# A change to a kernel

A Trainium2 kernel in raw Bass. Each change is traced through the code before it is run; then its result is given, and at the end why.

## The inputs

From the reference program:

~~~python
D_MODEL = 1024
BATCH = 1
SEQ = 256
DEPTH = 2
GRID_W = 64
HEAD_DIM = 64
ATTN_HEADS = 8
ATTN_KV_HEADS = 2
ATTN_WIDTH = ATTN_HEADS * HEAD_DIM
KV_WIDTH = ATTN_KV_HEADS * HEAD_DIM
HY_HEADS = 4
HY_WIDTH = HY_HEADS * HEAD_DIM
HY_ORDER = 2
FN_GROUPS = 4
FN_WIDTH = FN_GROUPS * HEAD_DIM
D_MIX = ATTN_WIDTH + HY_WIDTH + FN_WIDTH
HY_PROJ = (HY_ORDER + 1) * HY_WIDTH
IN_COLS = ATTN_WIDTH + 2 * KV_WIDTH + HY_PROJ + FN_WIDTH
Q_BLOCK = 128
ROPE_THETA = 10000.0
SHORT_CONV = 3
HY_BANDS = 8
HY_POS_FEATS = 1 + 2 * HY_BANDS
HY_FILTER_WIDTH = 64
HY_FILTERS = HY_ORDER * 2 * HY_WIDTH
HY_FAST_DECAY_PCT = 0.3
HY_SLOW_DECAY_PCT = 1.5
HY_DECAY_TARGET = 1e-2
PEER_KEYS = 128
PEER_EXPERTS = PEER_KEYS * PEER_KEYS
PEER_HEADS = 8
PEER_DK = 256
PEER_TOPK = 16
PEER_TOKEN_BLOCK = 128
EPS = 1e-6
kernel_name = 'hybrid_attn_hyena_fnet_peer_encoder'
_drawn_inputs = setup_inputs
def setup_inputs(seed: int = 0) -> dict:
    key = jax.random.key(seed)
    ks = jax.random.split(key, 32)
    def nrm(k, shape, scale):
        return jax.random.normal(k, shape, jnp.float32) * scale
    def gain(k, shape):
        return 1.0 + 0.02 * jax.random.normal(k, shape, jnp.float32)
    return {
        'x': nrm(ks[0], (BATCH, SEQ, D_MODEL), 1.0),
        'norm1_g': gain(ks[1], (DEPTH, D_MODEL)),
        'w_in': nrm(ks[2], (DEPTH, D_MODEL, IN_COLS), D_MODEL ** -0.5),
        'q_norm_g': gain(ks[3], (DEPTH, HEAD_DIM)),
        'k_norm_g': gain(ks[4], (DEPTH, HEAD_DIM)),
        'hy_conv_w': nrm(ks[5], (DEPTH, SHORT_CONV, HY_PROJ), SHORT_CONV ** -0.5),
        'hy_conv_b': nrm(ks[6], (DEPTH, HY_PROJ), 0.02),
        'hy_w1': nrm(ks[7], (DEPTH, HY_POS_FEATS, HY_FILTER_WIDTH), HY_POS_FEATS ** -0.5),
        'hy_b1': nrm(ks[8], (DEPTH, HY_FILTER_WIDTH), 0.02),
        'hy_freq1': gain(ks[9], (DEPTH, HY_FILTER_WIDTH)),
        'hy_w2': nrm(ks[10], (DEPTH, HY_FILTER_WIDTH, HY_FILTER_WIDTH), HY_FILTER_WIDTH ** -0.5),
        'hy_b2': nrm(ks[11], (DEPTH, HY_FILTER_WIDTH), 0.02),
        'hy_freq2': gain(ks[12], (DEPTH, HY_FILTER_WIDTH)),
        'hy_w3': nrm(ks[13], (DEPTH, HY_FILTER_WIDTH, HY_FILTERS), HY_FILTER_WIDTH ** -0.5),
        'hy_bias': nrm(ks[14], (DEPTH, HY_ORDER, HY_WIDTH), 0.1),
        'fn_w': nrm(ks[15], (DEPTH, FN_GROUPS, HEAD_DIM, HEAD_DIM), HEAD_DIM ** -0.5),
        'fn_b': nrm(ks[16], (DEPTH, FN_WIDTH), 0.02),
        'mix_norm_g': gain(ks[17], (DEPTH, D_MIX)),
        'w_out': nrm(ks[18], (DEPTH, D_MIX, D_MODEL), D_MIX ** -0.5),
        'norm2_g': gain(ks[19], (DEPTH, D_MODEL)),
        'peer_w_query': nrm(ks[20], (DEPTH, D_MODEL, PEER_HEADS * PEER_DK), D_MODEL ** -0.5),
        'peer_sub_keys': nrm(ks[21], (DEPTH, 2, PEER_HEADS, PEER_KEYS, PEER_DK // 2), (PEER_DK // 2) ** -0.5),
        'peer_u': nrm(ks[22], (DEPTH, PEER_EXPERTS, D_MODEL), D_MODEL ** -0.5),
        'peer_v': nrm(ks[23], (DEPTH, PEER_EXPERTS, D_MODEL), PEER_HEADS ** -0.5),
        'final_g': gain(ks[24], (D_MODEL,)),
    }
def setup_inputs(seed=0):
    import zlib
    import numpy as np
    out = dict(_drawn_inputs(seed))
    spreads = {}
    factors = {'hy_freq2': 2.676, 'final_g': 2.815}
    for name, (base, spread) in spreads.items():
        noise = np.random.default_rng([zlib.crc32(name.encode()), seed]).standard_normal(out[name].shape)
        drawn = base * np.exp(spread * noise) if base else spread * noise
        out[name] = __import__('jax').numpy.asarray(drawn.astype(out[name].dtype))
    for name, factor in factors.items():
        out[name] = (out[name] * factor).astype(out[name].dtype)
    return out
~~~

## The kernel

This version passes the check below. Parts that the changes do not touch are left out, as marked.

~~~python
from contextlib import ExitStack
import concourse.bass as bass
from concourse import mybir
ALU = mybir.AluOpType
ACT = mybir.ActivationFunctionType
AX = mybir.AxisListType
F32 = mybir.dt.float32
F32R = mybir.dt.float32r
U32 = mybir.dt.uint32
P = 128
DEPTH = 2
SEQ = 256
D = 1024
TB = SEQ // P
# ... lines 15 to 73 left out
        self.sem, self.per_layer = sem, per_layer
def at(signal, layer, count):
    return signal.sem, layer * signal.per_layer + count
def hybrid_encoder(nc, x_in, w_proj, sub_keys, tab_u, tab_v, pvec, pmat, gain_qk, kconst, cfilter,
                   cdft, final_g, out):
    with ExitStack() as ctx:
        def sb(name, shape, dt=F32):
            return ctx.enter_context(nc.sbuf_tensor(name, shape, dt))
        def sig(name, per_layer):
            return Signal(ctx.enter_context(nc.semaphore(name)), per_layer)
        work = sb("work", [P, P, SEQ])
# ... lines 85 to 172 left out
        mixed_sq = area(MIXED_SQ, 2048).rearrange("p (k t) -> p k t", k=8)
        query_t = area(QUERY_T, HP * SEQ).rearrange("p (k t) -> p k t", k=HP)
        subk = area(SUBKEYS, HP * KEYS).rearrange("p (k n) -> p k n", k=HP)
        scores = area(SCORES, TB * HP * KEYS).rearrange("p (b k n) -> p b k n", b=TB, k=HP)
        cand = area(CAND, PH * TOPK * TOPK).rearrange("p (h a b) -> p h a b", h=PH, a=TOPK)
        v_top = onef[:, 0:512].rearrange("p (b k n) -> p b k n", b=TB, k=HP)
        i_top = onef[:, 512:1024].bitcast(U32).rearrange("p (b k n) -> p b k n", b=TB, k=HP)
        i_topf = onef[:, 1024:1536].rearrange("p (b k n) -> p b k n", b=TB, k=HP)
        best = onef[:, 1536:1792].rearrange("p (b h n) -> p b h n", b=TB, h=PH)
        pos = onef[:, 1792:2048].bitcast(U32).rearrange("p (b n) -> p b n", b=TB)
        minus_j = chosenf[:, 0:SEQ]
        iota_ps = ps[:, 7, 0:P]
        posf = onef[:, 1792:2048].bitcast(U32)
        place_u = onef[:, 0:512].bitcast(U32).rearrange("p (s n) -> p s n", s=2)
        v_first = ps[:, 2, 0:256].rearrange("p (m n) -> p m n", n=TOPK)
        place_f = ps[:, 3, :].rearrange("p (s n) -> p s n", s=2)
        eq = ps[:, 4:8, :].rearrange("p k c -> p (k c)").rearrange("p (n r) -> p n r", r=TOPK)
        const_in = sig("const_in", 0)
        x_landed = [sig(f"x_landed{b}", 0) for b in range(TB)]
        table_kept = sig("table_kept", 0)
        pv_in = sig("pv_in", 16)
        mlp_in = sig("mlp_in", 32)
        params_in = sig("params_in", 16 * PARAM_PIECES)
        dft_in = sig("dft_in", 16 * DFT_PIECES)
        gqk_in = sig("gqk_in", 16)
        subk_in = sig("subk_in", 16)
        raw_in = [sig(f"raw_in{s}", 16 * TILES // 4) for s in range(4)]
        hi_done = sig("hi_done", 2 * TILES)
        lo_pool = sig("lo_pool", LO_POOL)
        lo_dve = sig("lo_dve", LO_DVE)
        half_used = sig("half_used", 2 * TILES)
        dve_step = sig("dve_step", 0)
        mlp_ready = sig("mlp_ready", 2)
        mlp_taken = sig("mlp_taken", 2)
        sine_arg = sig("sine_arg", 2)
        sine_done = sig("sine_done", 2)
# ... lines 209 to 215 stand in the diff
        f_root_done = sig("f_root_done", 1)
        f_scaled = sig("f_scaled", 1)
        spec_ready = sig("spec_ready", 4)
        part_done = sig("part_done", 4)
        spec_done = sig("spec_done", 1)
        rope_tab_done = sig("rope_tab_done", 1)
        sq_sum = sig("sq_sum", 4)
        mean_sq = sig("mean_sq", 6)
        inv_root = sig("inv_root", 6)
        xn_done = sig("xn_done", 2 * TB)
        xT_ready = sig("xT_ready", 8)
        h_hi = sig("h_hi", 16)
        h_lo = sig("h_lo", 16)
        fn_m_ready = sig("fn_m_ready", 1)
        fn_m_done = sig("fn_m_done", 1)
        chan_done = sig("chan_done", 4)
        qkv_done = sig("qkv_done", TB)
        qk_sq = sig("qk_sq", 4)
        conv_done = sig("conv_done", 3)
        fold_done = sig("fold_done", 2)
        zT_ready = sig("zT_ready", 2)
        zT_done = sig("zT_done", 2)
        u_spec_ready = sig("u_spec_ready", 2)
        y_spec_done = sig("y_spec_done", 2)
        y_ready = sig("y_ready", 2)
        bias_done = sig("bias_done", 2)
        hyena_done = sig("hyena_done", 2)
        fn1_ready = sig("fn1_ready", 2)
        fn1_done = sig("fn1_done", 2)
        fn2_ready = sig("fn2_ready", 1)
        fn2_done = sig("fn2_done", 1)
        qk_mean = sig("qk_mean", TB)
        qk_sqrt = sig("qk_sqrt", 1)
        qk_root = sig("qk_root", 1)
        rope_done = sig("rope_done", 2)
        sines_done = sig("sines_done", 2)
# ... lines 252 to 316 left out
        def _(sp):
# ... lines 318 to 361 left out
            for l in range(DEPTH):
# ... lines 363 to 372 left out
                for n, c in enumerate(OUT_ORDER):
# ... lines 374 to 434 left out
        def _(pe):
            mm, tr = nc.tensor.matmul, nc.tensor.transpose
            pe.wait_ge(const_in.sem, 16)
            for l in range(DEPTH):
# ... lines 439 to 450 left out
                    mm(ps[:, bank, 0:256], fm[0:64, PM["w2"]:PM["w2"] + P], f_h1[0:64, :],
                       start=True, stop=True).then_inc(mlp_ready.sem, 1)
                def filter_taps(m, banks):
                    pe.wait_ge(*at(params_in, m, 16 * PARAM_PIECES))
                    pe.wait_ge(*at(sine_done, m, 2))
                    for n in range(2):
                        for b in range(TB):
                            rows = slice(64 * b, 64 * (b + 1))
                            last = mm(ps[:, banks[b] + n, :], f_h2[rows, b * P:(b + 1) * P],
                                      fm[rows, PM["w3"] + n * 512:PM["w3"] + (n + 1) * 512], start=True, stop=True)
                            if n == 1:
                                last.then_inc(taps_ready.sem, 1)
                def filter_norm(m, bank):
                    pe.wait_ge(*at(filt_total, m, 1))
                    for n in range(4):
                        last = mm(ps[:, bank, n:n + 1], f_total[:, n * P:(n + 1) * P], ones[:, 0:1], start=True, stop=True)
                    last.then_inc(f_norm_ready.sem, 1)
                def filter_spectrum(n, bank):
                    m, src = ((hcos, f_sum), (hsin, f_dif))[n // 2]
                    mm(ps[:, bank, :], m[:, n % 2, :], src[:, n % 2, :, :], start=True, stop=True)\
                        .then_inc(spec_ready.sem, 1)
                def fnet_matrix(m, bank):
                    pe.wait_ge(*at(params_in, m, 16 * PARAM_PIECES))
                    for n, name in enumerate(("bc", "bs")):
                        last = mm(ps[:, bank, n * 256:(n + 1) * 256], fc[:, CF[name]:CF[name] + P],
                                  fm[:, PM["fw"]:PM["fw"] + 256], start=True, stop=True)
                    last.then_inc(fn_m_ready.sem, 1)
                def transpose_x(done, first):
                    for b in range(TB):
                        pe.wait_ge(*at(xn_done, l, done + b + 1))
                        for k in range(DT):
                            last = tr(ps[:, first + k // 2, (k % 2) * 256 + b * P:(k % 2) * 256 + (b + 1) * P],
                                      xn[:, b, k * P:(k + 1) * P], ident)
                            if b == 1 and k % 2:
                                last.then_inc(xT_ready.sem, 1)
                def channels(k):
# ... lines 487 to 492 stand in the diff
                            mm(bank, hi, x_lo[:, k, :], start=(k == 0 and c % 2 == 0), stop=False,
                               skip_group_check=True)
                            mm(bank, hi, x_hi[:, k, :], start=False, stop=False, skip_group_check=True)
                            last = mm(bank, lo, x_hi[:, k, :], start=False, stop=(k == DT - 1), skip_group_check=True)
                        last.then_inc(half_used.sem, 1)
                def qkv(k):
                    pe.wait_ge(*at(h_hi, l, k + 1))
                    pe.wait_ge(*at(h_lo, l, k + 1))
                    for h in range(2):
                        in_halves(B0 + k, h)
                        hi, lo = half(tab_hi, B0 + k, h, 384), half(tab_lo, B0 + k, h, 384)
                        for b in range(TB):
                            tok = slice(b * P, (b + 1) * P)
                            bank = ps[:, 4 + 2 * b + h, 0:384]
                            mm(bank, x_hi[:, k, tok], lo, start=(k == 0), stop=False)
                            mm(bank, x_hi[:, k, tok], hi, start=False, stop=False)
                            last = mm(bank, x_lo[:, k, tok], hi, start=False, stop=(k == DT - 1))
                        last.then_inc(half_used.sem, 1)
                if l == 0:
                    pe.wait_ge(*at(layer_done, l, TB))
                    keep_clock(5, 5)
                    filter_layer_1(l, 4)
                    transpose_x(0, 0)
                    pe.wait_ge(*at(mlp_taken, l, 1))
                    qkv(0)
                    qkv(1)
                    qkv(2)
                    qkv(3)
                    filter_layer_2(l, 0)
                    qkv(4)
                    qkv(5)
                    pe.wait_ge(*at(h_lo, l, DT))
# ... lines 525 to 542 stand in the diff
                            pe.wait_ge(*at(layer_done, l, TB))
                        filter_spectrum(n, 4 + n)
                    transpose_x(0, 0)
# ... lines 546 to 552 stand in the diff
                    pe.wait_ge(*at(qkv_done, l, TB))
                    pe.wait_ge(*at(k_twice_done, l, 1))
                    for k in range(2):
                        for b in range(TB):
                            last = tr(ps[:, 7, k * 256 + b * P:k * 256 + (b + 1) * P],
                                      k_twice[:, b, k, :, :].rearrange("p e d -> p (e d)"), ident)
                    last.then_inc(qkT_ready.sem, 1)
                def queries_transposed():
                    pe.wait_ge(*at(rope_done, l, 2))
                    rope4 = rope.rearrange("p (b h d) -> p b h d", b=TB, h=10)
                    for g in range(2):
                        for k in range(2):
                            for b in range(TB):
                                last = tr(ps[:, 4 + g, k * 256 + b * P:k * 256 + (b + 1) * P],
                                          rope4[:, b, 4 * g + 2 * k:4 * g + 2 * k + 2, :].rearrange("p h d -> p (h d)"),
                                          ident)
                        last.then_inc(qkT_ready.sem, 1)
                def hyena_transposes(o):
                    pe.wait_ge(*at(fold_done, l, o + 1))
                    for b in range(TB):
                        for c in range(2):
                            last = tr(ps[:, 0, b * 256 + c * P:b * 256 + (c + 1) * P], folded[:, b, c, :], ident)
                    last.then_inc(zT_ready.sem, 1)
                def hyena_forward(o):
                    pe.wait_ge(*at(zT_done, l, o + 1))
                    pe.wait_ge(*(at(y_spec_done, l, 1) if o else at(fn1_done, l, 2)))
                    pe.wait_ge(*at(chan_done, l, 4))
                    for n, m, f, part in ((0, PE_, 0, 0), (0, PO, 1, 1), (1, QE, 0, 1), (1, QO, 1, 0)):
                        last = mm(ps[:, 1 + n, f * 256:(f + 1) * 256], fold_mat("fwd", m), z_t[:, part, :],
                                  start=True, stop=True)
                    last.then_inc(u_spec_ready.sem, 1)
                def hyena_inverse(o):
                    pe.wait_ge(*at(y_spec_done, l, o + 1))
                    for c in range(2):
                        for part, terms in enumerate((((0, 0, PE_), (1, 1, QO)), ((1, 0, QE), (0, 1, PO)))):
                            for step, (n, f, m) in enumerate(terms):
# ... lines 589 to 599 left out
                def fnet_positions():
# ... lines 601 to 603 left out
                    for q in range(2):
                        for b in range(TB):
                            for n, name in enumerate(("fc", "fs")):
# ... lines 607 to 860 left out
                else:
                    with pe.Fori(1, FILTER0) as i:
                        v_product(i, False, False)
                    for i in range(FILTER0, FILTER1):
                        if i == FILTER0:
                            pe.wait_ge(*at(gated, l, (P - GATE0) // 2))
                            filter_layer_1(l + 1, 0)
                        if i == FILTER0 + 2:
                            filter_layer_2(l + 1, 1)
                        if i == FILTER0 + 4:
                            filter_taps(l + 1, (0, 2))
                        if i == FILTER0 + 7:
                            filter_norm(l + 1, 0)
                            fnet_matrix(l + 1, 1)
                        v_product(i, False, False)
                    with pe.Fori(FILTER1, 31) as i:
                        v_product(i, False, False)
                v_product(31, False, True)
        @block.scalar
        def _(act):
            fn = nc.scalar.activation
            act.wait_ge(table_kept.sem, 1)
            fn(small[:, 125:126], small[:, 124:125], ACT.Square)
            for l in range(DEPTH):
                def upper(n, h, width=512):
                    if n >= 2:
                        act.wait_ge(*at(half_used, l, 2 * n - 2 if n in (A0, A0 + 1) else 2 * n + h - 3))
                    if h == 0:
                        act.wait_ge(*at(raw_in[n % 4], l, 16 * (n // 4 + 1)))
                    fn(half(tab_hi, n, h, width), half(raw, n, h, width), ACT.Copy).then_inc(hi_done.sem, 1)
                def square_sums():
                    for b in range(TB):
                        act.wait_ge(*at(layer_done, l, b + 1))
                        fn(x_lo[:, b * 4:(b + 1) * 4, :], x[:, b, :].rearrange("p (k t) -> p k t", k=4), ACT.Square,
                           accum_out=ss[:, b:b + 1]).then_inc(sq_sum.sem, 1)
                def transposed_upper(gain, ready, first):
                    for k in range(DT):
                        if k % 2 == 0:
                            act.wait_ge(*at(xT_ready, l, ready + k // 2 + 1))
                        fn(x_hi[:, k, :], ps[:, first + k // 2, (k % 2) * 256:(k % 2) * 256 + 256], ACT.Copy,
# ... lines 901 to 906 stand in the diff
                    act.wait_ge(*at(half_used, l, h - 3))
                    upper(0, h, 384)
                if l:
                    first_upper(0)
                    first_upper(1)
                square_sums()
                if l:
                    for n in range(4):
                        spectrum_part(n, 4 + n)
                else:
                    upper(0, 0, 384)
                    upper(0, 1, 384)
                upper(1, 0, 384)
                upper(1, 1, 384)
                act.wait_ge(*at(pv_in, l, 16))
                transposed_upper("g1", 0, 0)
                def sine(m, n):
                    act.wait_ge(*at(sine_arg, m, n + 1))
                    rows = slice(0, (64, P)[n])
                    fn((f_h1, f_h2)[n][rows, :], arg[rows, :], ACT.Sin).then_inc(sine_done.sem, 1)
                def filter_squares(m, b):
                    act.wait_ge(*at(filt_done, m, b + 1))
                    fn(filt_sq[:, b, :, :, :], filt[:, b, :, :, :], ACT.Square).then_inc(filt_sq_done.sem, 1)
                for n in range(2, 8):
                    upper(n, 0, 384)
                    upper(n, 1, 384)
                    if l == 0:
                        if n in (3, 5):
                            sine(l, (n - 3) // 2)
# ... lines 936 to 947 stand in the diff
                        act.wait_ge(*at(sines_done, l, 1))
                    start, cols = b * 640 + h * 384, (384, 256)[h]
                    fn(rope[:, start:start + cols], ps[:, 4 + 2 * b + h, 0:cols], ACT.Square).then_inc(qk_sq.sem, 1)
                fn(small[:, 46:47], ones[:, 0:1], ACT.Sqrt)
                upper(10, 0)
                upper(10, 1)
                act.wait_ge(*at(qk_mean, l, TB))
                fn(ms20, ss20, ACT.Sqrt, bias=HEAD * EPS).then_inc(qk_sqrt.sem, 1)
                fn(small[:, 45:46], neg_half, ACT.Exp)
                upper(11, 0)
                upper(11, 1)
                act.wait_ge(*at(rope_done, l, 1))
                act.wait_ge(*at(qk_root, l, 1))
                for b in range(TB):
                    for g in range(KV_HEADS):
                        start = b * 640 + A_W + g * HEAD
                        last = fn(k_twice[:, b, g, :, :], rope[:, start:start + HEAD].rearrange("p (a d) -> p a d", a=1)
                                  .broadcast_to([P, 2, HEAD]), ACT.Copy,
                                  scale=r20[:, 10 * b + HEADS + g:10 * b + HEADS + g + 1])
                last.then_inc(k_twice_done.sem, 1)
                upper(12, 0)
                upper(12, 1)
                for g, dst in ((3, k_t), (0, q_t[:, 0:2, :]), (1, q_t[:, 2:4, :])):
                    act.wait_ge(*at(qkT_ready, l, (2, 3, 0, 1)[g]))
                    fn(dst, ps[:, 4 + g, :].rearrange("p (k t) -> p k t", k=2), ACT.Copy,
                       scale=1.0 if g == 3 else float(HEAD) ** 0.5).then_inc(qkT_done.sem, 1)
                upper(13, 0)
                upper(13, 1)
                def exponentials(u):
                    act.wait_ge(*at(max_done, l, u + 1))
                    for s in range(4):
                        head = 10 * (u // 2) + 2 * s + u % 2
                        last = fn(probs[u][:, s, :],
                                  ps[:, UNIT_BANKS[u] + s // 2, (s % 2) * 256:(s % 2) * 256 + 256], ACT.Exp,
                                  bias=nmx[:, 4 * u + s:4 * u + s + 1], scale=r20[:, head:head + 1],
                                  accum_out=rs[:, 4 * u + s:4 * u + s + 1])
# ... lines 984 to 986 left out
                for n in (14, 15):
                    upper(n, 0)
                    upper(n, 1)
# ... lines 990 to 1001 left out
                def hyena_bias(o):
                    act.wait_ge(*at(f_scaled, l, 1))
                    act.wait_ge(*(at(hyena_done, l, 1) if o else at(conv_done, l, 1)))
                    for c in range(2):
                        for part, src in enumerate((conv[:, c, 0:P], conv[:, c, 2 * P - 1:P - 1:-1])):
# ... lines 1007 to 1020 left out
                def output_upper(n):
                    upper(O0 + n, 0)
                    upper(O0 + n, 1)
# ... lines 1024 to 1062 left out
                upper(Q0, 0)
                upper(Q0, 1)
# ... lines 1065 to 1069 left out
                upper(Q0 + 1, 0)
                upper(Q0 + 1, 1)
                transposed_upper("g2", 4, 4)
                for n in range(Q0 + 2, Q0 + 10):
                    upper(n, 0)
                    upper(n, 1)
# ... lines 1076 to 1078 left out
                for n in range(Q0 + 10, U0 + 1):
                    upper(n, 0)
                    upper(n, 1)
                upper(U0 + 1, 0)
                upper(U0 + 1, 1)
# ... lines 1084 to 1200 left out
        def _(pool):
            tt = nc.gpsimd.tensor_tensor
            pool.wait_ge(const_in.sem, 16)
            for l in range(DEPTH):
                def inverse_root(n, dst, src, width):
                    pool.wait_ge(*at(mean_sq, l, n))
                    tt(dst, src, neg_half.broadcast_to([P, width]), ALU.pow).then_inc(inv_root.sem, 1)
                def lower(n, h, width=512):
                    if n >= 2:
                        pool.wait_ge(*at(half_used, l, 2 * n - 2 if n in (A0, A0 + 1) else 2 * n + h - 3))
                    pool.wait_ge(*at(hi_done, l, 2 * n + h + 1))
                    tt(half(tab_lo, n, h, width), half(raw, n, h, width), half(tab_hi, n, h, width).bitcast(F32),
                       ALU.subtract).then_inc(lo_pool.sem, 1)
                if l:
                    lower(B0, 0, 384)
                    lower(B0, 1, 384)
                pool.wait_ge(*at(layer_done, l, TB))
                inverse_root(1, rinv, ms, 2)
                if l:
                    pool.wait_ge(*at(xn_done, l, TB))
                def rope_tables(m, b, step):
                    gains = gqk.rearrange("p (h d) -> p h d", d=HEAD)
                    g5 = gqk.rearrange("p (h a e d) -> p h a e d", h=10, a=2, e=2)
                    if step == 2:
                        return tt(cos_g[:, b, :].rearrange("p (h d) -> p h d", d=HEAD), gains,
                                  cos_r[:, b:b + 1, :].broadcast_to([P, 10, HEAD]), ALU.mult)
                    sins = sin_r[:, b:b + 1, :].rearrange("p o (a e d) -> p o a e d", a=2, e=2)
                    sing = sin_g[:, b, :].rearrange("p (h a e d) -> p h a e d", h=10, a=2, e=2)
                    return tt(sing[:, :, :, step, :], g5[:, :, :, 1 - step, :],
                              sins[:, :, :, step, :].broadcast_to([P, 10, 2, 16]), ALU.mult)
                for n in range(B0, B0 + DT):
                    if l == 0 and n >= B0 + 2:
                        if n == B0 + 2:
                            pool.wait_ge(*at(gqk_in, l, 16))
                        last = rope_tables(l, (n - B0 - 2) // 3, (n - B0 - 2) % 3)
                        if n == B0 + 7:
                            last.then_inc(rope_tab_done.sem, 1)
                    if l == 0 or n > B0:
                        lower(n, 0, 384)
                        lower(n, 1, 384)
# ... lines 1241 to 1246 stand in the diff
                    if l == 0 and n == A0 + 2:
                        filter_root(l)
                for n in range(O0, O0 + 2):
                    lower(n, 0)
                    lower(n, 1)
                inverse_root(2, r6[:, 4:6], ms6[:, 4:6], 2)
                for n in range(O0 + 2, Q0):
                    if n == O0 + 4:
                        inverse_root(3, r6[:, 0:2], ms6[:, 0:2], 2)
                    lower(n, 0)
                    lower(n, 1)
                inverse_root(4, r6[:, 2:4], ms6[:, 2:4], 2)
                for b in range(TB):
                    inverse_root(5 + b, rinv[:, b:b + 1], ms[:, b:b + 1], 1)
                def u_lower(i):
                    for s in range(4):
                        for h in range(2):
                            pool.wait_ge(*at(half_used, l, i * 8 + 2 * (U0 + s) + h - 3))
                            pool.wait_ge(*at(hi_done, l, i * 8 + 2 * (U0 + s) + h + 1))
                            tt(half(tab_lo, s, h), half(raw, s, h), half(tab_hi, s, h).bitcast(F32),
                               ALU.subtract).then_inc(lo_pool.sem, 1)
                def set_ones(start, end):
                    tt(area(start, P), ones, ones, ALU.mult)
                    return nc.gpsimd.memset(area(start + P, end - start - P), 1.0)
                pool.wait_ge(*at(xT_ready, l, 8))
                set_ones(UNIT_A, CAND).then_inc(unit_set.sem, 1)
                with pool.Fori(0, EARLY // 4) as i:
                    u_lower(i)
                pool.wait_ge(*at(topk_done, l, 1))
                set_ones(CAND, P * SEQ).then_inc(unit_set.sem, 1)
                nc.gpsimd.memset(area(GATE0 * SEQ, UNIT_A - GATE0 * SEQ), 1.0).then_inc(unit_set.sem, 1)
                with pool.Fori(GATE0 // 4, GATE1 // 4) as i:
                    u_lower(i)
                if l + 1 < DEPTH:
                    pool.wait_ge(*at(gqk_in, l + 1, 16))
                    for b in range(TB):
# ... lines 1283 to 1292 left out
        def _(dve):
# ... lines 1294 to 1300 left out
            for l in range(DEPTH):
# ... lines 1302 to 1336 left out
                def filter_decay(m, b, bank):
                    dve.wait_ge(*at(taps_ready, m, b + 1))
                    v.tensor_tensor(filt[:, b, :, :, :].rearrange("p o e c -> p (o e) c"),
                                    ps[:, bank:bank + 2, :].rearrange("p k (e c) -> p (k e) c", c=256),
                                    decay[:, b:b + 1, :].broadcast_to([P, 4, 256]), ALU.mult)\
                        .then_inc(filt_done.sem, 1)
                def filter_sum(b):
                    mask = kc[:, KC["not_first"]:KC["not_first"] + 1] if b == 0 else 1.0
                    return v.scalar_tensor_tensor(f_sum[:, b, :, :], filt[:, b, :, 1, :], mask, filt[:, b, :, 0, :],
                                                  ALU.mult, ALU.add)
                def filter_difference(b):
                    return v.tensor_tensor(f_dif[:, b, :, :], filt[:, b, :, 1, :], filt[:, b, :, 0, :], ALU.subtract)
# ... lines 1349 to 1352 left out
                                    filt_sq[:, 0, :, 1, :], ALU.add).then_inc(filt_total.sem, 1)
                def filter_mean(m, bank):
                    dve.wait_ge(*at(f_norm_ready, m, 1))
                    v.tensor_scalar(f_ms, ps[:, bank, 0:4], EPS, None, ALU.add).then_inc(f_mean.sem, 1)
                def filter_scale(m):
                    dve.wait_ge(*at(f_root_done, m, 1))
                    taps = pv[:, PV["cw"]:PV["cw"] + 24].rearrange("p (n c) -> p n c", c=6)[:, :, 2:6]
                    v.tensor_tensor(taps, taps, f_r.rearrange("p (a c) -> p a c", a=1).broadcast_to([P, 4, 4]), ALU.mult)
                    link(v.tensor_tensor(f_n, f_ms, f_r, ALU.mult))
                    hb = pv[:, PV["hb"]:PV["hb"] + 4]
                    v.tensor_tensor(hb, hb, f_n, ALU.mult).then_inc(f_scaled.sem, 1)
                    dve.wait_ge(*at(f_scaled, m, 1))
                def filter_spectra():
                    dve.wait_ge(*at(part_done, l, 4))
                    for k, one, two, op in ((0, 0, 1, ALU.add), (1, 0, 1, ALU.subtract),
                                            (2, 2, 3, ALU.add), (3, 3, 2, ALU.subtract)):
                        last = v.tensor_tensor(spec[:, k, :, :].rearrange("p o c -> p (o c)"), spec_part[:, one, :],
                                               spec_part[:, two, :], op)
                    last.then_inc(spec_done.sem, 1)
                def fnet_matrix(m, bank):
                    dve.wait_ge(*at(fn_m_ready, m, 1))
                    v.tensor_copy(fn_m.rearrange("p m q c -> p (m q c)"), ps[:, bank, :]).then_inc(fn_m_done.sem, 1)
                if l == 0:
                    norm_scale()
                    dve.wait_ge(*at(pv_in, l, 16))
                    sine_taken(l, 0, 4)
                    transposed_lower("g1", 0, 0)
                    sine_turns(0)
                    sine_argument(0)
                    dve.wait_ge(*at(sine_done, l, 1))
                    sine_taken(l, 1, 0)
                    sine_turns(1)
                    sine_argument(1)
                    dve.wait_ge(*at(sine_done, l, 2))
                    dve.wait_ge(*at(params_in, l, 16 * PARAM_PIECES))
                    filter_decay(l, 0, 2)
# ... lines 1389 to 1400 stand in the diff
                    filter_spectra()
                v.memset(p_t[:, :, 0:1], 0.0)
                link(v.memset(p_t[:, :, 257:258], 0.0))
                def convolve(pair):
                    c0 = 2 * pair
                    dve.wait_ge(*at(chan_done, l, (3, 4, 2)[pair]))
                    for c in range(c0, c0 + 2):
                        last = v.tensor_scalar(conv[:, c, :], p_t[:, c, 0:256], par("cw", c), par("cb", c), ALU.mult, ALU.add)
                    link(last)
                    for tap in (1, 2):
                        for c in range(c0, c0 + 2):
                            last = v.scalar_tensor_tensor(conv[:, c, :], p_t[:, c, tap:tap + 256], par("cw", 6 * tap + c),
                                                          conv[:, c, :], ALU.mult, ALU.add)
                        if tap == 1:
                            link(last)
                    last.then_inc(conv_done.sem, 1)
                def hyena_fold(o):
                    dve.wait_ge(*(at(hyena_done, l, 1) if o else at(conv_done, l, 1)))
                    ahead, back = conv[:, 0:2, 0:P], conv[:, 0:2, 2 * P - 1:P - 1:-1]
                    v.tensor_tensor(folded[:, 0, :, :], ahead, back, ALU.add)
                    v.tensor_tensor(folded[:, 1, :, :], ahead, back, ALU.subtract).then_inc(fold_done.sem, 1)
                def hyena_multiply(o):
                    dve.wait_ge(*at(spec_done, l, 1))
                    dve.wait_ge(*at(u_spec_ready, l, o + 1))
                    re = ps[:, 1, :].rearrange("p (k c) -> p k c", k=2)
                    im = ps[:, 2, :].rearrange("p (k c) -> p k c", k=2)
                    v.tensor_tensor(prod[:, 0, :, :], re, spec[:, 0:2, o, :], ALU.mult)
                    v.tensor_tensor(prod[:, 1, :, :], im, spec[:, 2:4, o, :], ALU.mult)
                    v.tensor_tensor(prod[:, 2, :, :], re, spec[:, 2:4, o, :], ALU.mult)
                    link(v.tensor_tensor(prod[:, 3, :, :], im, spec[:, 0:2, o, :], ALU.mult))
                    v.tensor_tensor(y_spec[:, 0, :, :], prod[:, 0, :, :], prod[:, 1, :, :], ALU.subtract)
                    v.tensor_tensor(y_spec[:, 1, :, :], prod[:, 2, :, :], prod[:, 3, :, :], ALU.add)\
                        .then_inc(y_spec_done.sem, 1)
                def hyena_gate(o):
                    dve.wait_ge(*at(y_ready, l, o + 1))
                    dve.wait_ge(*at(y_spec_done, l, o + 1))
# ... lines 1437 to 1720 left out
                    gate_quad(i)
                gate_quad(GATE1 // 4 - 1, last=True)
                def tail_quad(i, first=False):
                    for s in range(4):
                        for h in range(2):
                            if s or not first:
                                u_lower_half(i, s, h)
                        if s == 2 or (s == 0 and not first):
                            sum_pair(i * 2 + s // 2 - 1, (s // 2 + 1) % 2)
                        elif s % 2:
                            gate_pair(i * 2 + s // 2 - 1, (s // 2 + 1) % 2, GROUPS)
                tail_quad(GATE1 // 4, first=True)
                with dve.Fori(GATE1 // 4 + 1, 32) as i:
                    tail_quad(i)
                def v_lower(i, s, h):
                    dve.wait_ge(*at(half_used, l, i * 8 + 2 * (V0 + s) + h - 3))
                    dve.wait_ge(*at(hi_done, l, i * 8 + 2 * (V0 + s) + h + 1))
                    v.tensor_tensor(half(tab_lo, s, h), half(raw, s, h), half(tab_hi, s, h).bitcast(F32),
                                    ALU.subtract).then_inc(lo_dve.sem, 1)
                def following_filter(i, s):
                    m, step = l + 1, (i - FILTER0, s)
                    if step == (0, 1):
                        dve.wait_ge(*at(pv_in, m, 16))
                        sine_taken(m, 0, 0)
                        sine_turns(0)
                    if step in ((0, 2), (2, 2)):
                        sine_argument(step[0] // 2)
                    if step == (2, 1):
                        dve.wait_ge(*at(sine_done, m, 1))
                        sine_taken(m, 1, 1)
                        sine_turns(1)
                    if step == (4, 1):
                        dve.wait_ge(*at(params_in, m, 16 * PARAM_PIECES))
                        filter_decay(m, 0, 0)
                    if step == (4, 2):
                        filter_decay(m, 1, 2)
# ... lines 1757 to 1767 stand in the diff
                        fnet_matrix(m, 1)
                        filter_mean(m, 0)
                    if step == (7, 3):
                        filter_scale(m)
                def v_quad(i, first=False, beside=None):
                    for s in range(4):
                        v_lower(i, s, 0)
                        v_lower(i, s, 1)
                        dve.wait_ge(*at(whi_done, l, i * 4 + s + 1))
                        v.tensor_tensor(w_lo[:, s % 2, :], work[:, i * 4 + s, :], w_hi[:, s % 2, :].bitcast(F32),
                                        ALU.subtract).then_inc(wlo_done.sem, 1)
                        if beside:
                            beside(i, s)
                        if first and s == 1:
                            sum_pair(63, 1)
                        if first and s == 3:
                            gate_pair(63, 1, GROUPS)
                dve.wait_ge(*at(weighted, l, GROUPS))
                v_quad(0, True)
                settled(dve)
                if l + 1 == DEPTH:
                    with dve.Fori(1, 32) as i:
                        v_quad(i)
                else:
                    with dve.Fori(1, FILTER0) as i:
                        v_quad(i)
                    for i in range(FILTER0, FILTER1):
                        v_quad(i, beside=following_filter)
                    settled(dve)
                    with dve.Fori(FILTER1, 32) as i:
                        v_quad(i)
                if l + 1 < DEPTH:
                    dve.wait_ge(*at(first_block, l, 2))
                    for b in range(TB):
                        if b == 1:
                            dve.wait_ge(*at(half_used, l, 2 * TILES))
# ... lines 1804 to 1829 left out
def constants():
# ... lines 1831 to 1870 left out
    for i, f in enumerate((even, odd)):
# ... lines 1872 to 1879 left out
def layouts(i):
# ... lines 1881 to 1893 left out
    for n, name in enumerate(("hy_b1", "hy_freq1", "hy_b2", "hy_freq2")):
# ... lines 1895 to 1928 left out
~~~

## The check

Each version is built for the chip and then run in the instruction-level simulator with its race detector on. The run must end, and the outputs must be finite and agree with the reference within bounds. A version can fail by a data race, a semaphore race, a deadlock, NaN or inf, wrong values, a read of memory that it has not written, or a refusal by the build. The simulator fills memory that was never written with NaN and refuses most reads of bytes that still belong to an earlier tile. The race detector takes semaphore waits and drains, with what follows from them, as order. Queue order serves between TensorE's matmuls and transposes, except in the row-tile case below; on another engine it does not order a compute instruction's write after an earlier compute instruction's read, whatever the distance. It also counts as data races, when nothing orders them, two engines on one PSUM bank and 32-partition quadrant, reads included; two matmuls from different row tiles of one tiling mode into one bank and quadrant; and two Pool instructions in which different Q7 cores both read or both write the same 16 partitions, the cores being counted from each operand's start partition. A wait on an engine's compute instruction covers its earlier compute instructions. Most reads of SBUF or PSUM bytes last written under another tensor's name are refused, padding included.

## Change 1, to the kernel above

~~~diff
--- before.py
+++ after.py
@@ -209,7 +209,7 @@
         taps_ready = sig("taps_ready", TB)
         filt_done = sig("filt_done", TB)
         filt_sq_done = sig("filt_sq_done", TB)
-        sumdif_done = sig("sumdif_done", 1)
+        sumdif_done = sig("sumdif_done", 4)
         filt_total = sig("filt_total", 1)
         f_norm_ready = sig("f_norm_ready", 1)
         f_mean = sig("f_mean", 1)
@@ -487,6 +487,10 @@
                     for h in range(2):
                         in_halves(A0 + k, h)
                         for c in range(4 * h, 4 * h + 4):
+                            if k == 0 and c in (2, 4):
+                                pe.wait_ge(*at(part_done, l, 2 + c // 2))
+                            if k == 0 and c == 6:
+                                pe.wait_ge(*at(f_mean, l, 1))
                             bank = ps[:, c // 2, (c % 2) * 256:(c % 2) * 256 + 256]
                             col = slice((c % 4) * P, (c % 4 + 1) * P)
                             hi, lo = half(tab_hi, A0 + k, h)[:, col], half(tab_lo, A0 + k, h)[:, col]
@@ -525,18 +529,17 @@
                     filter_taps(l, (2, 0))
                     qkv(6)
                     qkv(7)
-                    pe.wait_ge(*at(sumdif_done, l, 1))
-                    filter_spectrum(0, 0)
-                    filter_spectrum(1, 3)
-                    fnet_matrix(l, 1)
-                    filter_spectrum(2, 2)
-                    pe.wait_ge(*at(part_done, l, 1))
-                    filter_norm(l, 0)
-                    pe.wait_ge(*at(fn_m_done, l, 1))
-                    filter_spectrum(3, 1)
-                    pe.wait_ge(*at(f_mean, l, 1))
+                    pe.wait_ge(*at(filt_done, l, TB))
+                    fnet_matrix(l, 0)
+                    for n, bank in enumerate((3, 2, 1)):
+                        pe.wait_ge(*at(sumdif_done, l, n + 1))
+                        filter_spectrum(n, bank)
+                    pe.wait_ge(*at(sumdif_done, l, 4))
+                    pe.wait_ge(*at(part_done, l, 2))
+                    filter_spectrum(3, 2)
+                    filter_norm(l, 3)
                 else:
-                    pe.wait_ge(*at(sumdif_done, l, 1))
+                    pe.wait_ge(*at(sumdif_done, l, 4))
                     pe.wait_ge(*at(layer_done, l, 1))
                     for n in range(4):
                         if n == 2:
@@ -546,7 +549,6 @@
                     pe.wait_ge(*at(part_done, l, 4))
                     for k in range(DT):
                         qkv(k)
-                pe.wait_ge(*at(part_done, l, 4))
                 pe.wait_ge(*at(fn_m_done, l, 1))
                 pe.wait_ge(*at(h_lo, l, DT))
                 def keys_transposed():
@@ -901,6 +903,7 @@
                            scale=par(gain, k)).then_inc(h_hi.sem, 1)
                 def spectrum_part(n, bank):
                     act.wait_ge(*at(filt_sq_done, l, TB))
+                    act.wait_ge(*at(sumdif_done, l, 4))
                     act.wait_ge(*at(spec_ready, l, n + 1))
                     fn(spec_part[:, n, :], ps[:, bank, :], ACT.Copy).then_inc(part_done.sem, 1)
                 def first_upper(h):
@@ -936,12 +939,15 @@
                         if n == 7:
                             for b in range(TB):
                                 filter_squares(l, b)
+                upper(8, 0)
+                upper(8, 1)
+                for h in range(2):
+                    if l == 0:
+                        spectrum_part(h, 3 - h)
+                    upper(9, h)
                 if l == 0:
-                    for n, bank in enumerate((0, 3, 2, 1)):
-                        spectrum_part(n, bank)
-                for n in (8, 9):
-                    upper(n, 0)
-                    upper(n, 1)
+                    spectrum_part(2, 1)
+                    spectrum_part(3, 2)
                 act.wait_ge(*at(half_used, l, 2 * (B0 + DT)))
                 for h, b in ((1, 0), (1, 1), (0, 0), (0, 1)):
                     if (h, b) == (0, 0):
@@ -1241,6 +1247,8 @@
                 def filter_root(m):
                     pool.wait_ge(*at(f_mean, m, 1))
                     tt(f_r, f_ms, neg_half.broadcast_to([P, 4]), ALU.pow).then_inc(f_root_done.sem, 1)
+                if l == 0:
+                    pool.wait_ge(*at(sumdif_done, l, 4))
                 for n in range(A0, A0 + DT):
                     lower(n, 0)
                     lower(n, 1)
@@ -1389,12 +1397,12 @@
                     filter_decay(l, 1, 0)
                     dve.wait_ge(*at(filt_done, l, 2))
                     for b in range(TB):
-                        filter_sum(b)
-                        last = filter_difference(b)
-                    last.then_inc(sumdif_done.sem, 1)
+                        filter_sum(b).then_inc(sumdif_done.sem, 1)
+                    for b in range(TB):
+                        filter_difference(b).then_inc(sumdif_done.sem, 1)
+                    fnet_matrix(l, 0)
                     filter_total(l)
-                    fnet_matrix(l, 1)
-                    filter_mean(l, 0)
+                    filter_mean(l, 3)
                 else:
                     norm_scale()
                     transposed_lower("g1", 0, 0)
@@ -1757,11 +1765,9 @@
                     if step == (5, 0):
                         dve.wait_ge(*at(filt_done, m, 2))
                     if step in ((5, 0), (5, 1)):
-                        filter_sum(s)
+                        filter_sum(s).then_inc(sumdif_done.sem, 1)
                     if step in ((5, 2), (5, 3)):
-                        last = filter_difference(s - 2)
-                        if s == 3:
-                            last.then_inc(sumdif_done.sem, 1)
+                        filter_difference(s - 2).then_inc(sumdif_done.sem, 1)
                     if step == (6, 0):
                         filter_total(m)
                     if step == (7, 0):
~~~

### Trace

1. The diff, hunk by hunk.
   - `sumdif_done` goes from 1 to 4 counts per layer.
   - `channels` gains PE waits at k == 0, before c = 2, 4 and 6, for banks 1, 2 and 3.
   - PE, layer 0: `fnet_matrix` moves to bank 0, spectra 0..3 to banks 3, 2, 1, 2, and `filter_norm` to bank 3. In the layer 1 branch the wait becomes count 4.
   - PE: the wait `part_done` 4 after the branch goes.
   - ACT: `spectrum_part` also waits `sumdif_done` 4.
   - ACT, layer 0: the four spectrum parts are spread among `upper(9, h)` and after it, with banks 3, 2, 1, 2.
   - Pool, layer 0: a wait on `sumdif_done` 4 before the A0 lowers.
   - DVE, layer 0: four increments; `fnet_matrix(l, 0)` moves before `filter_total`; `filter_mean` reads bank 3.
   - DVE `following_filter`: four increments for layer m.

2. Counts of `sumdif_done`. In layer 0 `filter_sum(0)`, `filter_sum(1)`, `filter_difference(0)` and `filter_difference(1)` give 1, 2, 3, 4. For m = 1, steps (5,0) and (5,1) run `filter_sum(s).then_inc`, giving 5 and 6. Steps (5,2) and (5,3) run `filter_difference(s - 2).then_inc`, giving 7 and 8. `at(sumdif_done, 1, 4)` is 1·4 + 4 = 8, so the printed uses in PE and `spectrum_part` agree. All increments come from DVE, so no two engines can meet one wait. Any use in omitted lines cannot be seen.

3. Does each early spectrum read finished data? `m, src = ((hcos, f_sum), (hsin, f_dif))[n // 2]` with `src[:, n % 2, :, :]`: n = 0 reads f_sum[0], n = 1 f_sum[1], n = 2 f_dif[0], n = 3 f_dif[1]. The loop waits n + 1 = 1, 2, 3 and then 4 for n = 3. These are exactly the counts of the four DVE writes in their order. Closed.

4. Can the first PE writes in layer 0 hit a bank that DVE still reads? `filter_taps(l, (2, 0))` puts b = 0 in banks 2 and 3 and b = 1 in banks 0 and 1. `filter_decay(l, 0, 2)` and `filter_decay(l, 1, 0)` read them, each incrementing `filt_done`. `pe.wait_ge(*at(filt_done, l, TB))` waits for 2 before `fnet_matrix(l, 0)`. All four banks are free, so bank 0 and the later banks 3, 2, 1 are safe.

5. Reuse of banks 2 and 3. ACT runs `spectrum_part(h, 3 - h)`: n = 0 from bank 3, n = 1 from bank 2. Then it runs `spectrum_part(2, 1)` and `spectrum_part(3, 2)`. PE's list is 3, 2, 1 and then 2, so the pairs match. Spectrum 3 rewrites bank 2 only after `part_done` 2, which is ACT's read of bank 2 and covers its earlier read of bank 3. `filter_norm(l, 3)` follows the same wait. `filter_mean(l, 3)` reads bank 3 after `f_norm_ready`. While DVE copies bank 0 for `fn_m`, PE and ACT are in banks 1 to 3. No shared bank is left open.

6. Can `channels(0)` overwrite any of these? The bank is c // 2. Bank 0 (c = 0, 1): `pe.wait_ge(*at(fn_m_done, l, 1))` stays after the branch. c = 2 waits `part_done` 2 + 1 = 3, the read of spectrum 2 in bank 1. c = 4 waits 2 + 2 = 4, the second read of bank 2. c = 6 waits `f_mean` 1, the DVE read of bank 3. Each wait stands before an even c, where `start=(k == 0 and c % 2 == 0)` opens the bank's group, so the second 256 columns also follow. For k above 0, PE queue order carries it. The split by h puts c = 4 and 6 after half 1 arrives, which changes nothing here.

7. What else leaned on the removed `part_done` 4? In layer 1, spectra go to banks 4 + n and the branch keeps its own `part_done` 4 before `qkv`. In layer 0 the spectra use banks 0 to 3 only. `keys_transposed` writes bank 7 and `queries_transposed` banks 4 and 5, outside them. `hyena_forward` waits `chan_done` 4. The call order of these helpers is in omitted lines; on the printed lines every bank of the group 0 to 3 has its own guard. DVE's `filter_spectra` still waits `part_done` 4 itself.

8. Why does `spectrum_part` need `sumdif_done` 4? Formerly `spec_ready` 1 followed the single `sumdif_done`, so the DVE reads of `filt` were over before ACT wrote `spec_part`. Now `spec_ready` 1 follows only the first sum. If `spec_part` shares bytes with `filt`, as the `filt_sq_done` wait suggests, the DVE differences could still be reading. The added wait restores that order exactly, and ACT's own squares are covered by `filt_sq_done`. Closed.

9. DVE order: `fnet_matrix(l, 0)` now writes `fn_m` before `filter_total` reads `filt_sq`. Could they share bytes? The placements are omitted. In layer 1 the matrix copied at step (7,0) must survive the later writes to `spec_part`, so `fn_m` is not within those bytes. Whether it touches `filt_sq` is not visible, and this point stays a small remainder. `filter_norm` still waits `filt_total` before reading `f_total`.

10. Cycles. PE: `qkv(7)`, `filt_done` 2, fnet, spectra 0 to 2, `part_done` 2, spectrum 3, `filter_norm`. ACT reaches `spectrum_part(0)` after `upper(8, h)`, which needs `half_used` 2·8 − 2 = 14, i.e. through `qkv(6)`. `upper(9, 0)` needs 16, reached at `qkv(7)`, already behind PE by then. So parts 0 and 1 come without anything later from PE. DVE: the fnet copy needs only `fn_m_ready`, issued before PE's first spectrum wait; then `filter_total` needs the squares, issued by ACT at n == 7. Then `filter_norm` proceeds and `filter_mean` follows. No ring.

11. Pool: the new wait sits after the B0 lowers 0..7. `sumdif_done` 4 needs taps, which PE issues before `qkv(6)`; that needs earlier halves, sines, `h_lo` and `params_in`. Nothing before it needs `lower(8)`. `lower(9, 0)` needs `hi_done` 19, after ACT's `spectrum_part(0)`, which needs `sumdif_done` 4 and `spec_ready` 1, not Pool's A0 work. `filter_root` at A0 + 2 waits `f_mean`, which needs parts 0 and 1, PE's `filter_norm` and the DVE chain. PE waits at c = 6 for `f_mean`, and that chain needs no channel matmul. The order of `hi_done` increments stays 8/0, 8/1, 9/0, 9/1, so the Pool's counts stand.

12. Layer 1: `channels(0)` waits `part_done` 4 + 3 = 7 and 8, and `f_mean` 2. The four ACT parts come from banks 4..7 before `transposed_upper`. `f_mean` 2 comes from `following_filter` in layer 0, whose PE and DVE sides still agree on bank 1 for fnet and bank 0 for the norm. These pass at once.

13. No operand shape or engine changes; only banks and waits move. The riskiest new access is spectrum 3 into bank 2, already used by spectrum 1. `pe.wait_ge(*at(part_done, l, 2))` closes it, and the c = 4 wait on count 4 closes its successor. The remaining doubt is the placement of `fn_m` and unseen uses of `sumdif_done`. The forecast is that the version passes.

Verdict before the run: it passes the check (chance of passing: 88 in 100).

### Result

The version passed the check. It also gave the right result on a Trainium2 chip.

## Why change 1 passed

A near version failed with a data race:

~~~text
RaceCondition: Single-core race (core 0)
WRITE(work) without proper synchronization with prior op READ(work) which is DVE instruction #33, but this WRITE is only synchronized with DVE instructions through #31.
Prior Instruction I-9021 : DVE TensorTensor out=[dt.float32@work_set+13056:[[32768, 128], [1, 512]]] in=[dt.float32@work_set+8192:[[32768, 128], [512, 2], [1, 256]], dt.float32@work_set+7936:[[32768, 128], [512, 2], [1, 256]]] op=AluOpType.subtract  update:S[sumdif_done]++1
[cut]
~~~

From that version to this one:

~~~diff
--- before.py
+++ after.py
@@ -904,4 +904,5 @@
                 def spectrum_part(n, bank):
                     act.wait_ge(*at(filt_sq_done, l, TB))
+                    act.wait_ge(*at(sumdif_done, l, 4))
                     act.wait_ge(*at(spec_ready, l, n + 1))
                     fn(spec_part[:, n, :], ps[:, bank, :], ACT.Copy).then_inc(part_done.sem, 1)
~~~

The easiest place to break was the ACT write of `spec_part` over bytes that DVE still reads. `filter_sum(b).then_inc(sumdif_done.sem, 1)` lets PE start spectrum 0 at count 1, so `spec_ready` 1 no longer implies that the `filter_difference` reads of `filt` are over. The added `act.wait_ge(*at(sumdif_done, l, 4))` makes every copy follow all four operations; `filt_sq_done` orders only ACT's own squares.

The near version lacks that single line. Its message names a DVE subtract that increments `sumdif_done`, which is `filter_difference`, reading `work`, and a write to `work` ordered only through DVE instruction #31 while the read is #33. The writer is cut off; it is likely a `spectrum_part` copy, since that function holds the only differing line, though on ACT the same wait also orders the writes that follow it, such as `upper(9, h)`. Likely an early part, because spectra 0 and 1 are ordered only after the sums.

The deciding rule is the check's: a compute instruction's write must be ordered after another engine's earlier read of the same bytes by a wait or drain, or what follows from them. The banks hold too: spectrum 3 reuses bank 2 after `part_done` 2, and `channels` enters banks 1, 2 and 3 after `part_done` 3, `part_done` 4 and `f_mean`.

The trace in hindsight. The forecast was right. Step 8 decided it: it saw that `spec_ready` 1 now follows only the first sum and named the wait that protects `filt`. No step's argument is false, but step 13's "only banks and waits move" is too narrow: ACT and DVE instructions change order as well, as steps 1 and 9 note in part, and `filter_sum(1)` now precedes `filter_difference(0)`. Recounted: `sumdif_done` 8 for layer 1, `half_used` 14 and 16, `hi_done` 19, and `part_done` 7 and 8 all agree.

Step 8 inferred the shared bytes; the near message supports that. Step 9 left `fn_m` against `filt_sq` open, and step 2 unseen uses of `sumdif_done`; the pass closes both for the check. Step 13 ranked bank 2 as riskiest, whereas the near run failed at the work buffer. Step 11 tested the new Pool wait only for a cycle; what it guards, now that `upper(8, h)` precedes the spectrum copies, depends on left-out placements.

To carry over. When one completion count is split so that a consumer may start after the first part, check each later write that relied on the old count to cover all reads of the bytes it overwrites, and see that it is ordered after the last of those reads.
